# A change to a kernel

A Trainium2 kernel in raw Bass. Each change is traced through the code before it is run; then its result is given, and at the end why.

## The inputs

From the reference program:

~~~python
D_MODEL = 1024
BATCH = 1
SEQ = 1024
DEPTH = 1
MLA_HEADS = 8
MLA_NOPE = 64
MLA_ROPE = 32
MLA_V = 64
MLA_QK = MLA_NOPE + MLA_ROPE
MLA_Q_RANK = 256
MLA_KV_RANK = 128
RET_HEADS = 4
RET_DK = 64
RET_DV = 128
CHUNK = 128
Q_BLOCK = 128
D_FF = 4 * D_MODEL
ROPE_BASE = 10000.0
EPS = 1e-5
MLA_WIDTH = MLA_HEADS * MLA_V
RET_WIDTH = RET_HEADS * RET_DV
MIX_WIDTH = MLA_WIDTH + RET_WIDTH
ALPHA = (2.0 * DEPTH) ** 0.25
BETA = (8.0 * DEPTH) ** -0.25
IN_SPLITS = (MLA_Q_RANK, MLA_KV_RANK, MLA_ROPE,
             RET_HEADS * RET_DK, RET_HEADS * RET_DK, RET_WIDTH, RET_WIDTH)
IN_WIDTH = sum(IN_SPLITS)
IN_OFFSETS = tuple(int(v) for v in np.cumsum(IN_SPLITS)[:-1])
CHUNK_2 = 64
MEM_LEN = 256
EPS_2 = 1e-6
DA_HEADS = 4
DA_QK_DIM = D_MODEL // 16
DA_V_DIM = 2 * DA_QK_DIM
DA_QK_COLS = DA_HEADS * 2 * DA_QK_DIM
DA_WIDTH = DA_HEADS * DA_V_DIM
GLA_HEADS = 4
GLA_K_DIM = D_MODEL // 16
GLA_V_DIM = D_MODEL // 8
GLA_QK_COLS = GLA_HEADS * GLA_K_DIM
GLA_GATE_RANK = 16
def setup_inputs(seed=0):
    out = dict(first_inputs(seed))
    for name, value in second_inputs(seed + 1).items():
        if name != "x":
            out[name + "_2"] = value
    return out
def setup_inputs(seed=0):
    import zlib
    import numpy as np
    out = dict(_drawn_inputs(seed))
    spreads = {}
    factors = {'mla_q_norm': 8.0,
     'w_uq': 3.151,
     'mla_kv_norm': 5.114,
     'ret_gn_g': 4.909,
     'ret_gn_b': 5.673,
     'da_q_norm_2': 3.379,
     'da_k_norm_2': 3.148,
     'da_out_norm_2': 3.391,
     'gla_out_norm_2': 3.862,
     'norm_cross_2': 5.33,
     'norm_mem_2': 7.755,
     'cross_q_norm_2': 6.221,
     'cross_k_norm_2': 8.0,
     'b_group_2': 47.416,
     'b_expert_2': 33.08,
     'norm_ffn_2': 8.0}
    for name, (base, spread) in spreads.items():
        noise = np.random.default_rng([zlib.crc32(name.encode()), seed]).standard_normal(out[name].shape)
        drawn = base * np.exp(spread * noise) if base else spread * noise
        out[name] = __import__('jax').numpy.asarray(drawn.astype(out[name].dtype))
    for name, factor in factors.items():
        out[name] = (out[name] * factor).astype(out[name].dtype)
    return out
~~~

## The kernel

This version passes the check below. Parts that the changes do not touch are left out, as marked.

~~~python
import itertools
import math
from contextlib import ExitStack
import numpy as np
import concourse.bass as bass
from concourse import mybir
F32 = mybir.dt.float32
F32R = mybir.dt.float32r
I32 = mybir.dt.int32
U32 = mybir.dt.uint32
BF16 = mybir.dt.bfloat16
ALU = mybir.AluOpType
# ... lines 13 to 59 left out
    def up(self):
        self.n += self.by
        return self.h
# ... lines 63 to 68 left out
        assert all(h is not self.h for h, _ in self.pool)
# ... lines 70 to 77 left out
    def wait_ge(self, h, v):
        if v > self.seen.get(id(h), 0):
            self.eng.wait_ge(h, v)
            self.seen[id(h)] = v
def program(nc, X, out, cst, scr):
    ctx = ExitStack()
    with ctx:
# ... lines 85 to 93 left out
        PS = ctx.enter_context(nc.psum_tensor("PS", [128, 8, 512], F32))
        pe, dve, act, gps, sp = nc.tensor, nc.vector, nc.scalar, nc.gpsimd, nc.sync
        P, V, A, G, S = Waits(pe), Waits(dve), Waits(act), Waits(gps), Waits(sp)
# ... lines 97 to 112 left out
        vs, as_, gs = by_dve("dve_step"), by_act("act_step"), by_pool("pool_step")
# ... lines 114 to 123 left out
        def slot(i, n=1):
            if i < 2:
                return XR[:, i * SL:(i + n) * SL]
            return area[1][:, (i - 2) * SL:(i - 2 + n) * SL]
        def C(name):
            a, n = CONSTS[name]
            return CT[:, a:a + n]
        def mm(o, pairs, start=True, stop=True):
            for n, (l, r) in enumerate(pairs):
                ins = pe.matmul(o, l, r, start=(start and n == 0), stop=(stop and n == len(pairs) - 1), skip_group_check=True)
            return ins
# ... lines 135 to 139 left out
        def tr(o, i):
            k = i.shape[0]
            return pe.transpose(o, i, C("ident")[0:k, 0:k])
        st_at = [0]
        st_names = {}
        def st(name, n):
            if name not in st_names:
                st_names[name] = (st_at[0], n)
                st_at[0] += n
                assert st_at[0] <= 1280, st_at
            a, m = st_names[name]
            assert m == n
            return ST[:, a:a + n]
# ... lines 153 to 160 left out
        def h4(ap):
            return ap.rearrange("p (h n) -> p h n", h=4)
        def b4(ap, n, parts=128):
            return ap.unsqueeze(2).to_broadcast([parts, ap.shape[1], n])
        bank = [(vs.h, 0)] * 8
# ... lines 166 to 232 left out
        def act_setup():
            A.wait_ge(*c_in[1])
            act.activation(ce, cc, ACT.Exp, scale=-1.0).then_inc(ce_ok.up(), 1)
        def act_lambda():
            A.wait_ge(*lam_ok[1])
            act.activation(le, ls, ACT.Exp).then_inc(le_ok.up(), 1)
# ... lines 239 to 256 left out
        def pe_setup():
# ... lines 258 to 262 left out
            tr(PS[:, 7, 128:136], POSR).then_inc(cols_pe.up(), 1)
# ... lines 264 to 289 left out
        def pe_lambda():
            P.wait_ge(*nl_ok[1])
            P.wait_ge(*cols_ok[1])
            mm(PS[:, 7, 0:1], [(C("one")[0:1, :], nl1)]).then_inc(nl_mm.up(), 1)
# ... lines 294 to 296 left out
        def dve_angles():
            V.wait_ge(*cst_in[1])
            V.wait_ge(*cols_ok[1])
            for t in range(8):
                dve.tensor_scalar(RA[:, t, :], C("inv"), posf[:, t:t + 1], None, ALU.mult).then_inc(vs.up(), 1)
# ... lines 302 to 464 left out
        bank[0], bank[1], bank[2], bank[3] = fm_ev[13], fm_ev[14], fm_ev[15], fm_ev[16]
        bank[4], bank[5], bank[6], bank[7] = mod_row[3], mod_row[2], mod_ok[1], cols_ok[1]
# ... lines 467 to 550 left out
        aq_w, aq_mm, ar_ok = by_dve("aq_w"), by_pe("aq_mm"), by_dve("ar_ok")
# ... lines 552 to 571 left out
        def pe_ada_unit(u):
# ... lines 573 to 578 left out
            mm(PS[64:65, ROW_BANK[t], 256 * h:256 * h + 256], [(C("one")[:, 0:1], AS[u % 2])]).then_inc(aq_mm.up(), 1)
# ... lines 580 to 605 left out
        bank[0], bank[1], bank[2], bank[3] = lat_cp[5], lat_cp[6], lat_cp[7], lat_cp[8]
        bank[5], bank[7] = ar_ok[2], nlam_ok[1]
# ... lines 608 to 622 left out
        r_qk, r_v, r_g, r_tq, r_tk, r_s, r_c, r_kv, r_in = (
            by_pe(n) for n in ("r_qk", "r_v", "r_g", "r_tq", "r_tk", "r_s", "r_c", "r_kv", "r_in"))
# ... lines 625 to 699 left out
        def act_ret():
            A.wait_ge(*cst2_in[1])
            A.wait_ge(*kr_ok[1])
            for t in range(8):
# ... lines 704 to 716 left out
                act.activation(SG[:, t, :], PS[:, 2, :], ACT.Exp, scale=-1.0).then_inc(r_eg.up(), 1)
# ... lines 718 to 724 left out
        def dve_ret():
# ... lines 726 to 731 left out
            for t in range(8):
# ... lines 733 to 739 left out
                dve.tensor_tensor(h4(KZ), h4(RQK[:, 256:512]), b4(C("zet"), 64), ALU.mult).then_inc(r_kz.up(), 1)
# ... lines 741 to 744 left out
                dve.tensor_tensor(SC, PS[:, 5, :], C("dec"), ALU.mult).then_inc(r_sc.up(), 1)
# ... lines 746 to 748 left out
                dve.tensor_tensor(s4, s4, b4(C("gc")[0:64, :], 128, 64), ALU.mult).then_inc(vs.up(), 1)
# ... lines 750 to 753 left out
                dve.tensor_tensor(o3, h4(PS[:, 6, :]), b4(C("xi"), 128), ALU.mult).then_inc(r_xi.up(), 1)
# ... lines 755 to 781 left out
        bank[0], bank[1], bank[2], bank[3] = rq_cp[8], rv_cp[8], r_silu[8], r_sta[8]
        bank[4], bank[5], bank[6], bank[7] = rk_ev[8], r_sc[8], r_xi[8], r_add[8]
# ... lines 784 to 817 left out
        def act_lat_turn():
# ... lines 819 to 823 left out
            for n, (c, th) in enumerate(LT):
# ... lines 825 to 827 left out
                act.activation(o, PS[:, n % 2, :], ACT.Copy, scale=sc).then_inc(lt_ev.up(), 1)
# ... lines 829 to 851 left out
        bank[0], bank[1] = lt_ev[5], lt_ev[6]
# ... lines 853 to 856 left out
        for g in range(2):
# ... lines 858 to 888 left out
            def act_turn_heads(t):
                A.wait_ge(*m_tq[t + 1])
                act.copy(QT[0:96, :, 128 * t:128 * t + 128], h4(PS[0:96, 2, :])).then_inc(m_qt.up(), 1)
            def act_heads():
# ... lines 893 to 896 left out
                for t in range(8):
                    QTM, KTM = TM[t % 2]
                    b0 = 4 * (t % 2)
                    k3 = h4(PS[:, b0 + 1, :])
# ... lines 901 to 903 left out
                    act.copy(QTM[:, :, 0:64], h4(PS[:, b0, 0:384])[:, :, 0:64]).then_inc(as_.up(), 1)
                    A.wait_ge(*m_k[t + 1])
                    act.copy(KTM[:, :, 0:64], k3[:, :, 0:64]).then_inc(as_.up(), 1)
                    act.copy(KTM[:, :, 64:96], KR[:, t, :].unsqueeze(1).to_broadcast([128, 4, 32])).then_inc(as_.up(), 1)
                    act.copy(h4(VA[:, t, :]), k3[:, :, 64:128]).then_inc(m_va.up(), 1)
# ... lines 909 to 913 left out
                if g == 0:
                    A.wait_ge(*cs_ok[1])
                    act.activation(ce, ce, ACT.Exp).then_inc(as_.up(), 1)
                act_turn_heads(7)
            def dve_turn_heads(t):
                V.wait_ge(*m_tk[t + 1])
                dve.tensor_copy(KT[0:96, :, 128 * t:128 * t + 128], h4(PS[0:96, 3, :])).then_inc(m_kt.up(), 1)
# ... lines 921 to 1012 left out
            def dve_att():
                for n in range(NI + 2):
                    if n < NI:
# ... lines 1016 to 1021 left out
                        dve.tensor_tensor(d, d, C("caus"), ALU.add).then_inc(vs.up(), 1)
# ... lines 1023 to 1059 left out
        def project(tag, x_mm, wd, src, scale_of, areas, first_load, pe_ready, act_ready, dve_ready, dve_evac, evac_done,
# ... lines 1061 to 1115 left out
            def act_project():
                act_ready()
                for m in range(16):
                    th, c = m // 8, order[m % 8]
                    A.wait_ge(*x_tr[m + 1])
                    act.activation(xh3[:, c, 512 * th:512 * th + 512], PS[:, m % 4, :], ACT.Copy,
                                   scale=scale_of(c)).then_inc(x_hi.up(), 1)
# ... lines 1123 to 1171 left out
        def pe_late_mod():
            P.wait_ge(*modr_in[1])
            P.wait_ge(*bank[3])
            tr(PS[:, 3, 0:16], MODR).then_inc(mod2_tr.up(), 1)
# ... lines 1176 to 1206 left out
        QB = [CSN[:, 0:512], C("dec")]
# ... lines 1208 to 1216 left out
        ss8 = st("ss8", 8)
# ... lines 1218 to 1226 left out
        nb8 = st("nb8", 8)
# ... lines 1228 to 1243 left out
        def pe_ff_turn(th, cs):
            for c in cs:
# ... lines 1246 to 1248 left out
                for u in range(4):
                    ins = tr(PS[:, 4 * th + c % 4, 128 * u:128 * u + 128], XRES[:, 4 * th + u, 128 * c:128 * c + 128])
                ins.then_inc(f_tr.up(), 1)
        def act_ff_turn(th, cs):
            A.wait_ge(*ab2_ok[1])
            A.wait_ge(*wo_mm[24 if th == 0 else 32])
            for c in cs:
# ... lines 1256 to 1259 left out
                act.activation(QB[m % 2], ps, ACT.Identity, scale=A2[:, c:c + 1], bias=B2[:, c:c + 1]).then_inc(f_q.up(), 1)
                act.activation(XHH[:, c, 512 * th:512 * th + 512], ps, ACT.Identity, scale=A2[:, c:c + 1],
                               bias=B2[:, c:c + 1]).then_inc(f_hi.up(), 1)
        def dve_ff_turn(th, cs):
            for c in cs:
                m = 8 * th + c
                o = (slice(None), c, slice(512 * th, 512 * th + 512))
# ... lines 1267 to 1277 left out
        F1 = [(cc, fb, th) for th in range(2) for cc in range(2) for fb in range(2)]
# ... lines 1279 to 1281 left out
        def pe_ff():
            for g in range(8):
                for m, (cc, fb, th) in enumerate(F1):
# ... lines 1285 to 1292 left out
                    mm3(PS[:, m % 4, :], [(wh[:, k, 128 * fb:128 * fb + 128], wl[:, k, 128 * fb:128 * fb + 128],
# ... lines 1294 to 1305 left out
        def pe_u_turn(th):
            P.wait_ge(*u_ok[4 * th + 4])
            for c in range(8):
                P.wait_ge(*(u_done(8 * th + c - 3) if 8 * th + c >= 4 else f1_sq[61 + c]))
                for u_ in range(4):
                    ins = tr(PS[:, c % 4, 128 * u_:128 * u_ + 128], U[:, 4 * th + u_, 128 * c:128 * c + 128])
# ... lines 1312 to 1317 left out
        def act_ff():
            for g in range(8):
# ... lines 1320 to 1322 left out
                for m, (cc, fb, th) in enumerate(F1):
# ... lines 1324 to 1335 left out
                    act.copy(HHH[:, 2 * cc + fb, 512 * th:512 * th + 512], QB[q % 2]).then_inc(f1_hi.up(), 1)
# ... lines 1337 to 1339 left out
            for t in range(8):
                act_ln_std(t, ln2_var, ln2_std)
                A.wait_ge(*ln2_nb[t + 1])
                act.activation(XRES[:, t, :], XRES[:, t, :], ACT.Identity, scale=rst[:, t:t + 1],
                               bias=nb8[:, t:t + 1]).then_inc(ln2_done.up(), 1)
                if t == 5:
                    for c in range(8):
                        A.wait_ge(*u_tr[c + 1])
                        act.activation(XT[:, c, 0:512], PS[:, c % 4, :], ACT.Copy, scale=nm[:, c:c + 1]).then_inc(xt3_a.up(), 1)
# ... lines 1349 to 1351 left out
        def act_rms(t, sq, ms, std):
            s_ = ss8[:, t:t + 1]
            act.activation(U[:, t, :], XRES[:, t, :], ACT.Square, accum_out=s_).then_inc(sq.up(), 1)
# ... lines 1355 to 1358 left out
        def act_u(t):
# ... lines 1360 to 1362 left out
            act.activation(U[:, t, :], XRES[:, t, :], ACT.Square, accum_out=s_).then_inc(um_sq.up(), 1)
            A.wait_ge(*um_sq[t + 1])
            act.activation(s_, s_, ACT.Sqrt, scale=1.0 / 1024, bias=epsc[:, 1:2]).then_inc(um_std.up(), 1)
            A.wait_ge(*um_r[t + 1])
            act.activation(U[:, t, :], XRES[:, t, :], ACT.Copy, scale=s_).then_inc(u_ok.up(), 1)
# ... lines 1368 to 1378 left out
        def dve_ff():
            for g in range(8):
# ... lines 1381 to 1383 left out
                for m, (cc, fb, th) in enumerate(F1):
                    q = 8 * g + m
                    o = (slice(None), 2 * cc + fb, slice(512 * th, 512 * th + 512))
# ... lines 1387 to 1479 left out
        bank[3] = mod_ok[2]
# ... lines 1481 to 1492 left out
        bank[4], bank[5], bank[6], bank[7] = f2_ev[125], f2_ev[126], f2_ev[127], f2_ev[128]
# ... lines 1494 to 1497 left out
        close(wu_in, wk_in, gng_in, gnb_in)
        wi2 = X["w_in_2"][0]
        WQK2, WV2, WG2 = (kmajor(s, wi2[:, a:a + 512]) for s, a in ((8, 1536), (7, 2048), (6, 2560)))
# ... lines 1501 to 1508 stand in the diff
        g_qk, g_gr = by_pe("g_qk"), by_pe("g_gr")
        gq_a, gq_v, gr_one, gr_ok = by_act("gq_a"), by_dve("gq_v"), by_dve("gr_one"), by_dve("gr_ok")
        def sp_gla():
# ... lines 1512 to 1524 left out
        LA, KE, LB = bc(2)[:, 0:256], bc(2)[:, 256:512], bc(2)[:, 512:768]
        g_z, g_l, g_v, g_kt, g_pp, g_pf, g_u0, g_u1, g_g, g_o = (
            by_pe("gla_" + n) for n in ("z", "l", "v", "kt", "pp", "pf", "u0", "u1", "g", "o"))
        a_ln, a_ee, a_ep, a_en, a_el, a_vg, a_ke, a_sq, a_eg = (
            by_act("gla_" + n) for n in ("ln", "ee", "ep", "en", "el", "vg", "ke", "sq", "eg"))
        v_la, v_k4, v_k3, v_k2, v_past, v_fut, v_q1, v_at0, v_at, v_s1, v_s0, v_ss, v_sg, v_go, v_eld = (
            by_dve("gla_" + n) for n in ("la", "k4", "k3", "k2", "past", "fut", "q1", "at0", "at", "s1", "s0", "ss",
                                         "sg", "go", "eld"))
        def pe_gate(t):
            P.wait_ge(*gw_in[2])
            P.wait_ge(*gr_ok[1 + t // 4])
            P.wait_ge(*(a_ke[t] if t else u_done(15)))
            mm(PS[:, 2, 0:256], [(GR[:, 128 * t:128 * t + 128], GW)]).then_inc(g_z.up(), 1)
        def act_gate(t):
# ... lines 1539 to 1542 left out
            act.activation(LB, LB, ACT.Exp, scale=-1.0).then_inc(as_.up(), 1)
            A.wait_ge(*as_.last)
            act.activation(LB, LB, ACT.Ln, bias=1.0).then_inc(a_ln.up(), 1)
        def dve_gate(t):
            V.wait_ge(*a_ln[t + 1])
            V.wait_ge(*g_l[3 * t])
# ... lines 1549 to 1557 stand in the diff
            P.wait_ge(*gqk_in[1])
            for n, (th, fb) in enumerate(GQK):
                if n == 4:
                    pe_gate_rows(0)
                    pe_u_turn(1)
                    P.wait_ge(*u_done(15))
                    P.wait_ge(*u_done(16))
                    P.wait_ge(*gr_ok[1])
# ... lines 1566 to 1577 stand in the diff
            for n, (th, fb) in enumerate(GQK):
                if n == 4:
                    for c in range(0, 8, 2):
# ... lines 1581 to 1589 stand in the diff
            V.wait_ge(*gr_one[1])
            V.wait_ge(*g_gr[th + 1])
            dve.tensor_copy(GR[0:16, 512 * th:512 * th + 512], PS[0:16, 4 + 2 * th, :]).then_inc(gr_ok.up(), 1)
        def dve_gla_in():
# ... lines 1594 to 1597 left out
            for n, (th, fb) in enumerate(GQK):
                if n == 4:
                    dve_gate_rows(0)
                    for c in range(1, 8, 2):
# ... lines 1602 to 1610 stand in the diff
        sp_gla()
        pool_gla()
        pe_gla_in()
# ... lines 1614 to 1629 stand in the diff
        DXL0, DWL, DXH, DXL, DWH = (x[:, :] for x in layout(
            ("DPAD0", 2 * SL, F32), ("DWL", SL, F32R), ("DPAD1", SL, F32), ("DXH", 2 * SL, F32R),
            ("DXL", 2 * SL, F32R), ("DWH", SL, F32R),
            rows=[("DPADR", SL, F32), ("DXL0", SL, F32R)]) if "PAD" not in x.name)
# ... lines 1634 to 1652 left out
        def act_dcut(i):
            A.wait_ge(*dw_in[i % 2][i // 2 + 1])
            if i == 0:
                A.wait_ge(*v_s1[8])
            elif i == 1:
                A.wait_ge(*v_go[7])
# ... lines 1659 to 1666 left out
        def dx_at(k):
            th, c = DX_ORDER[k]
            return slice(None), c, slice(512 * th, 512 * th + 512)
# ... lines 1670 to 1680 left out
        def pe_gla():
            for t in range(8):
                xt = [XT[:, k, 128 * t:128 * t + 128] for k in range(8)]
# ... lines 1684 to 1719 stand in the diff
                    pe_gate(t + 1)
# ... lines 1721 to 1748 stand in the diff
                act.copy(KE, PS[:, 2, 0:256]).then_inc(a_ke.up(), 1)
                if t < 7:
                    act_gate(t + 1)
                else:
                    act_dcut(0)
                    act_dx(0, 4)
                if t == 7:
                    A.wait_ge(*g_g[8])
# ... lines 1757 to 1763 stand in the diff
                A.wait_ge(*v_go[t])
                act.activation(SGS[t], PS[:, 1, :], ACT.Exp, scale=-1.0).then_inc(a_eg.up(), 1)
        def dve_gla_out(t):
            V.wait_ge(*a_sq[t + 1])
# ... lines 1768 to 1776 stand in the diff
            V.wait_ge(*gr_ok[2])
            V.wait_ge(*u_tr[16])
            dve.memset(AT, 0.0).then_inc(gz_ok.up(), 1)
            dve.memset(SS0, 0.0).then_inc(gz_ok.up(), 1)
            V.wait_ge(*gz_ok[2])
# ... lines 1782 to 1817 stand in the diff
                    V.wait_ge(*v_go[7])
                    dve_dcut(0)
# ... lines 1820 to 1829 stand in the diff
        pe_gla()
# ... lines 1831 to 1837 stand in the diff
        DQ = slot(2).rearrange("p (h n) -> p h n", h=4)
        DK = slot(3).rearrange("p (h n) -> p h n", h=4)
        DV = slot(8).rearrange("p (t n) -> p t n", t=8)
        DQT = [bc(0)[:, 256 * i:256 * i + 256] for i in range(4)]
        DSQ = [bc(1)[:, 256 * i:256 * i + 256] for i in range(4)]
        dss = st("dss", 16)
        daq8, daq8_ok = st("daq8", 1), by_dve("daq8_ok")
# ... lines 1845 to 1851 stand in the diff
        def sp_da():
            for i in range(2, 6):
# ... lines 1854 to 1862 stand in the diff
        def pe_da():
            for k_, (i, t) in enumerate(DA_STEPS):
                hh, ll = (dhalf(x, i).rearrange("p (k n) -> p k n", k=8) for x in (DWH, DWL))
                P.wait_ge(*dw_lo[i + 1])
                P.wait_ge(*dx_lo[8 * (t // 4) + 8])
                P.wait_ge(*(da_bank_done(k_ - 4) if k_ >= 4 else bank[DB[k_]]))
                mm3(PS[:, DB[k_ % 4], 0:256], [(DX3H[:, k, 128 * t:128 * t + 128], DX3L[k // 4][:, k % 4, 128 * t:128 * t + 128],
# ... lines 1870 to 1872 left out
        def act_da_turn(k):
            i, t = DA_STEPS[k]
            h0 = 2 * (i % 2)
            A.wait_ge(*d_tr[k + 1])
# ... lines 1877 to 1883 stand in the diff
            A.wait_ge(*g_o[8])
            for k_, (i, t) in enumerate(DA_STEPS):
                if 2 <= k_ < 34:
# ... lines 1887 to 1891 left out
                if i >= 4:
                    act.copy(DV[:, t, 256 * (i - 4):256 * (i - 4) + 256], PS[:, DB[k_ % 4], 0:256]).then_inc(dv_ok.up(), 1)
                else:
# ... lines 1895 to 1897 left out
                    act.activation(DSQ[k_ % 4], PS[:, DB[k_ % 4], 0:256], ACT.Square).then_inc(dsq_ok.up(), 1)
# ... lines 1899 to 1902 left out
        def dve_da():
            dve.tensor_scalar(daq8, cols["daq"], 64.0 ** -0.5, None, ALU.mult).then_inc(daq8_ok.up(), 1)
            dve_dcut(1)
            for k_, (i, t) in enumerate(DA_STEPS):
# ... lines 1907 to 1913 left out
                if i == 4:
                    o3 = h4(GO[:, t, :])
                    dve.tensor_tensor(o3, o3, b4(gss[:, 4 * t:4 * t + 4], 128), ALU.mult).then_inc(gon_ok.up(), 1)
                if i < 4:
# ... lines 1918 to 1927 left out
                    dve.tensor_tensor(quarters(DQT[k_ % 4]), quarters(PS[:, DB[k_ % 4], 0:256]), b4(d4, 64),
                                      ALU.mult).then_inc(dn_ok.up(), 1)
                if t == 0 and 1 <= i < 5:
                    dve_dcut(i + 1)
        sp_da()
# ... lines 1933 to 1941 stand in the diff
        PC = [s1_[:, 0:1024], s1_[:, 1024:2048]]
        PT2 = [s1_[:, 2048:3072], s1_[:, 3072:4096]]
        dos = st("dos", 32).rearrange("p (t h) -> p t h", t=8)
# ... lines 1945 to 1953 left out
        dag = st("dag", 1)
# ... lines 1955 to 1979 left out
        mss = st("mss", 2)
        SQC = bc(0)
        mem_in, mem_sq, mem_std, mem_ok = fetched("mem_in"), by_act("mem_sq"), by_act("mem_std"), by_dve("mem_ok")
        def act_mem():
            A.wait_ge(*mem_in[1])
            for t in range(2):
                A.wait_ge(*mem_sq.last)
                act.activation(SQC, MEM[:, t, :], ACT.Square, accum_out=mss[:, t:t + 1]).then_inc(mem_sq.up(), 1)
            A.wait_ge(*mem_sq[2])
            act.activation(mss, mss, ACT.Sqrt, scale=1.0 / 1024, bias=epsc[:, 1:2]).then_inc(mem_std.up(), 1)
# ... lines 1990 to 1999 left out
        def pe_da_att():
            P.wait_ge(*dqk_ok[32])
            P.wait_ge(*dv_ok[16])
            for n in range(NI + 2):
                if n < NI:
# ... lines 2005 to 2013 left out
                    for m in range(2):
                        mm(sflat(n, m)[:, nk - 128:nk], [(C("ident"), C("chm"))], start=False).then_inc(da_s.up(), 1)
                if 1 <= n <= NI:
# ... lines 2017 to 2020 left out
                    for j in range(min(i + 1, 4)):
                        ins = tr(PS[:, 4, 128 * j:128 * j + 128], PC[k % 2][:, 128 * j:128 * j + 128])
                    ins.then_inc(da_t0.up(), 1)
                    if i >= 4:
                        P.wait_ge(*(da_pt1[long_before(k)] if long_before(k) else bank[5]))
                        for j in range(4, i + 1):
                            ins = tr(PS[:, 5, 128 * j - 512:128 * j - 384], PC[k % 2][:, 128 * j:128 * j + 128])
# ... lines 2028 to 2036 left out
        def act_da_std(a, b):
            A.wait_ge(*da_sq[b])
            act.activation(dosf[:, a:b], dosf[:, a:b], ACT.Sqrt, scale=1.0 / 128, bias=epsc[:, 1:2]).then_inc(dos_std.up(), 1)
        def act_da_att():
            A.wait_ge(*d_mm[48])
            for n in range(NI + 3):
                if n < NI:
                    nk = 128 * (ITEMS[n][1] + 1)
                    for m in range(2):
# ... lines 2046 to 2049 left out
                        act.activation(PB1[n % 2][m][:, 0:nk], sflat(n, m)[:, 0:nk], ACT.Exp, bias=bi,
                                       accum_out=rs).then_inc(da_e.up(), 1)
                if n >= 3:
# ... lines 2053 to 2057 left out
                    act.activation(SQD, PS[:, 6 + k % 2, 0:128], ACT.Square, scale=da_sm(k, 0)[3],
# ... lines 2059 to 2074 left out
        def dve_da_normed(t):
            V.wait_ge(*dos_ok[1 + t // 4])
            V.wait_ge(*da_ev[4 * t + 4])
            dve.tensor_tensor(h4(DO[:, t, :]), h4(DO[:, t, :]), b4(dos[:, t, :], 128), ALU.mult).then_inc(don_ok.up(), 1)
        def dve_da_att():
            V.wait_ge(*d_mm[48])
            dve.tensor_scalar(dag, cols["daon"], 0.8, None, ALU.mult).then_inc(dag_ok.up(), 1)
            for n in range(NI + 3):
# ... lines 2083 to 2100 left out
                if n < NI:
                    nk = 128 * (ITEMS[n][1] + 1)
                    c2, pc = st(f"c2{n % 2}", 1), PC[n % 2][:, 0:nk]
# ... lines 2104 to 2132 left out
        bank[0] = bank[1] = bank[2] = bank[3] = da_e[2 * NI]
        bank[4], bank[5], bank[6], bank[7] = da_pt0[NI], da_pt1.last, da_ev[NI - 1], da_ev[NI]
        close(d_tr, dsq_ok, dstd_ok, dqk_ok, dv_ok, gstd_ok, dms_ok, dn_ok, gms_ok, grs_ok)
        close(g_v, g_g, g_o, a_el, a_vg, a_ke, v_q1, v_at, v_s1, v_s0, v_sg, v_go, dw_hi, dx_hi, dw_lo, dx_lo)
        close(a_ee, a_eg, a_sq, v_ss)
        close(daq8_ok, da_r, da_s, da_t0, da_t1, da_sq, da_b, da_c)
        MIX2 = [DO, GO]
# ... lines 2140 to 2194 left out
        css = st("css", 4)
# ... lines 2196 to 2223 left out
        def ck_turn(k):
            P.wait_ge(*kn_ok[k + 1])
            P.wait_ge(*(ck_ok[2 * k] if k else bank[6]))
            for c in range(4):
                ins = tr(PS[:, 6, 128 * c:128 * c + 128], KTM2[k % 2][:, 128 * c:128 * c + 128])
            ins.then_inc(ck_tr.up(), 1)
        def pe_ckv():
            P.wait_ge(*mem_ok[2])
            for c in range(8):
                P.wait_ge(*(mt_ok[c - 3] if c >= 4 else bank[c]))
                for t in range(2):
                    ins = tr(PS[:, c % 4, 128 * t:128 * t + 128], MEM[:, t, 128 * c:128 * c + 128])
# ... lines 2236 to 2248 left out
        def ck_evict(k):
            n, t = divmod(k, 2)
            A.wait_ge(*ck_tr[k + 1])
            for dc in range(2):
                act.activation(CK[:, 4 * dc + 2 * n:4 * dc + 2 * n + 2, 128 * t:128 * t + 128],
                               PS[:, 6, :].rearrange("p (h d n) -> p h d n", h=2, d=2)[:, :, dc, :], ACT.Copy,
                               scale=cols["ckn"][:, dc:dc + 1]).then_inc(ck_ok.up(), 1)
        def act_ckv():
            A.wait_ge(*wo2_mm[32])
            for c in range(8):
                A.wait_ge(*mt_tr[c + 1])
                act.activation(MEMT[:, c, :], PS[:, c % 4, 0:256], ACT.Copy,
                               scale=cols["nmem"][:, c:c + 1]).then_inc(mt_ok.up(), 1)
# ... lines 2262 to 2303 left out
        def act_ux(m):
# ... lines 2305 to 2307 left out
            act.activation(CXH3[:, c, :], PS[:, m % (4, 2)[th], :], ACT.Copy, scale=ncr[:, c:c + 1]).then_inc(ux_hi.up(), 1)
# ... lines 2309 to 2405 left out
        def act_cross():
# ... lines 2407 to 2413 left out
            for t in range(8):
                for dc in range(2):
                    A.wait_ge(*cq_tr[2 * t + dc + 1])
                    A.wait_ge(*cs_mm[t])
                    act.activation(CQT[:, dc, :, :], h4(PS[:, 2 + dc, :]), ACT.Copy,
                                   scale=cols["cqn"][:, dc:dc + 1]).then_inc(cqt_ok.up(), 1)
# ... lines 2420 to 2448 left out
        def dve_cross():
# ... lines 2450 to 2452 left out
            for t in range(8):
# ... lines 2454 to 2465 left out
                for m in range(2):
                    V.wait_ge(*cp_tr[2 * t + m + 1])
                    V.wait_ge(*co_mm[t])
                    dve.tensor_copy(CPT[:, m, :, :], h4(PS[:, 6 + m, :])).then_inc(cpt_ok.up(), 1)
# ... lines 2470 to 2475 left out
        bank[0] = bank[1] = cq_ok[8]
        bank[2], bank[3], bank[4], bank[5] = cqt_ok[15], cqt_ok[16], cp_ok[32], cp_ok[32]
        bank[6] = bank[7] = co_ok[8]
# ... lines 2479 to 2662 left out
        def act_rows(e, j):
            for hf in range(2):
# ... lines 2665 to 2667 left out
                act.copy(MXH[j % 2][:, 4 * hf:4 * hf + 4, :], h4(PS[:, hf, :])).then_inc(e.x_hi.up(), 1)
        def dve_rows(e, j):
            for hf in range(2):
                V.wait_ge(*e.x_hi[2 * j + hf + 1])
                o = (slice(None), slice(4 * hf, 4 * hf + 4), slice(None))
                dve.tensor_tensor(MXL[j % 2][o], h4(PS[:, hf, :]), MXH[j % 2][o].bitcast(F32), ALU.subtract).then_inc(
# ... lines 2674 to 2875 left out
        def dve_one_hot(o, i_, n, op):
            step().tensor_tensor(o, io[:, 0:n].unsqueeze(1).to_broadcast([128, i_.shape[1], n]), bt(i_, n), op).then_inc(vs.up(), 1)
# ... lines 2878 to 2891 left out
        def act_route():
            A.wait_ge(*ge_in[1])
            act.activation(ge, ge, ACT.Exp).then_inc(ge_ok.up(), 1)
            A.wait_ge(*dd_in[1])
            act.activation(dd, dd, ACT.Exp).then_inc(dd_ok.up(), 1)
        def dve_choose(a, b, known):
# ... lines 2898 to 2901 left out
            for t in range(a, b, 2):
                pair = PS[:, 2 if t < 4 else 3 if t < 6 else 4, 128 * (t % 4):128 * (t % 4) + 256]
                dve.tensor_tensor(LG[:, t:t + 2, :], pair.rearrange("p (t n) -> p t n", t=2)[:, :, 0:36],
                                  BR.unsqueeze(1).to_broadcast([128, 2, 36]), ALU.add).then_inc(vs.up(), 1)
# ... lines 2906 to 2918 left out
        def dve_route():
            V.wait_ge(*co2_mm[32])
            dve.tensor_copy(SUB, C("su")).then_inc(vs.up(), 1)
            dve.tensor_copy(ONEB, C("one")).then_inc(vs.up(), 1)
            dve.tensor_scalar(T16, C("tok"), C("tok")[:, 0:1], 1.0 / 128, ALU.subtract, ALU.mult).then_inc(vs.up(), 1)
# ... lines 2924 to 2928 left out
            dve.tensor_scalar(RBV[:, :, 0:32], OH, C("tok")[:, 0:1], None, ALU.mult).then_inc(vs.up(), 1)
            dve.tensor_tensor(RBV[:, :, 32:64].rearrange("p (k t) n -> p k t n", k=2),
                              OH.rearrange("p (k t) n -> p k t n", k=2),
                              T16.unsqueeze(1).unsqueeze(3).to_broadcast([128, 2, 8, 32]), ALU.mult).then_inc(vs.up(), 1)
# ... lines 2933 to 2938 left out
            for k in range(0, 16, 8):
                dve.tensor_tensor(PH[:, k:k + 8, :], io.unsqueeze(1).to_broadcast([128, 8, 128]),
                                  rk[:, k:k + 8].unsqueeze(2).to_broadcast([128, 8, 128]), ALU.is_equal).then_inc(ph_ok.up(), 1)
# ... lines 2942 to 2991 left out
        def pool_over_blocks():
# ... lines 2993 to 3002 left out
            gstep().tensor_tensor(prod, OH, os_.unsqueeze(1).to_broadcast(BX), ALU.mult).then_inc(gs.up(), 1)
# ... lines 3004 to 3009 left out
        def dve_over_rows():
            V.wait_ge(*blk_ok[1])
            V.wait_ge(*gs_mm[1])
            dve.tensor_tensor(PH2, io.unsqueeze(1).to_broadcast([128, 16, 128]),
                              rkm.unsqueeze(2).to_broadcast([128, 16, 128]), ALU.is_equal).then_inc(vs.up(), 1)
            full = prod.rearrange("p k n -> p (k n)")[:, 0:480].rearrange("p (j e) -> p j e", j=NOVF)
            dve.tensor_tensor(full, io[:, 0:NOVF].unsqueeze(2).to_broadcast([128, NOVF, 32]),
                              SC_[1][:, 16:48].unsqueeze(1).to_broadcast([128, NOVF, 32]), ALU.is_ge).then_inc(vs.up(), 1)
            dve.tensor_tensor(EQ2, io[:, 0:NOVF].unsqueeze(1).to_broadcast([128, 16, NOVF]),
                              blk.unsqueeze(2).to_broadcast([128, 16, NOVF]), ALU.is_equal).then_inc(eq2_ok.up(), 1)
# ... lines 3020 to 3024 left out
        def pool_over_rows():
            G.wait_ge(*eq2_ok[1])
            gps.tensor_scalar(RB2[:, :, 0:NOVF], EQ2, C("tok")[:, 0:1], None, ALU.mult).then_inc(ov_in.up(), 1)
            gps.tensor_tensor(RB2[:, :, NOVF:2 * NOVF].rearrange("p (k t) n -> p k t n", k=2),
                              EQ2.rearrange("p (k t) n -> p k t n", k=2),
                              T16.unsqueeze(1).unsqueeze(3).to_broadcast([128, 2, 8, NOVF]), ALU.mult).then_inc(ov_in.up(), 1)
            for i in range(3):
                gps.tensor_tensor(RB2[:, :, NOVF * (2 + i):NOVF * (3 + i)], EQ2,
                                  GTP[i].unsqueeze(2).to_broadcast([128, 16, NOVF]), ALU.mult).then_inc(ov_in.up(), 1)
# ... lines 3034 to 3096 left out
        P, V, A, G, S = outside
# ... lines 3098 to 3116 left out
~~~

## The check

Each version is built for the chip and then run in the instruction-level simulator with its race detector on. The run must end, and the outputs must be finite and agree with the reference within bounds. A version can fail by a data race, a semaphore race, a deadlock, NaN or inf, wrong values, a read of memory that it has not written, or a refusal by the build. The simulator fills memory that was never written with NaN and refuses most reads of bytes that still belong to an earlier tile.

## Change 1, to the kernel above

~~~diff
--- before.py
+++ after.py
@@ -1501,8 +1501,8 @@
         x_rows = scr[0].rearrange("(t p) d -> p t d", p=128)
         WGR = st("wgr", 128).rearrange("p (k n) -> p k n", k=8)
         GW = bc(1)[0:17, 512:768]
-        GQ = slot(9)[0:64, :].rearrange("p (h n) -> p h n", h=4)
-        GK = slot(10)[0:64, :].rearrange("p (h n) -> p h n", h=4)
+        GQ = slot(9)[:, 0:2048].rearrange("p (h n) -> p h n", h=2)
+        GK = slot(10)[:, 0:2048].rearrange("p (h n) -> p h n", h=2)
         GR = bc(0)[0:17, :]
         gqk_in, gv_in, gg_in, x_out = (landed(n) for n in ("gqk_in", "gv_in", "gg_in", "x_out"))
         wgr_in, gw_in = fetched("wgr_in"), fetched("gw_in")
@@ -1549,9 +1549,11 @@
             dve.scalar_tensor_tensor(out=LA, in0=PS[:, 2, 0:256], scalar=0.0, in1=LB, op0=ALU.min,
                                      op1=ALU.subtract).then_inc(v_la.up(), 1)
         GQK = [(th, fb) for th in range(2) for fb in range(4)]
+        def gq_done(n):
+            return (gq_v if n % 2 else gq_a)[n // 2 + 1]
         def pe_gate_rows(th):
             P.wait_ge(*wgr_in[1])
-            P.wait_ge(*gq_v[1 + 6 * th])
+            P.wait_ge(*gq_done(6 * th))
             mm(PS[0:16, 4 + 2 * th, :], [(WGR[:, k, :], XT[:, k, 512 * th:512 * th + 512])
                                      for k in range(8)]).then_inc(g_gr.up(), 1)
         def pe_gla_in():
@@ -1566,12 +1568,12 @@
                 if n == 6:
                     pe_gate(0)
                 P.wait_ge(*u_done(8))
-                P.wait_ge(*(gq_v[n - 3] if n >= 4 else bank[4 + fb]))
+                P.wait_ge(*(gq_done(n - 4) if n >= 4 else bank[4 + fb]))
                 mm(PS[:, 4 + fb, :], [(WQK2[0][:, k, 128 * fb:128 * fb + 128], XT[:, k, 512 * th:512 * th + 512])
                                       for k in range(8)]).then_inc(g_qk.up(), 1)
             pe_gate_rows(1)
         def gq_dst(th, fb):
-            return GQ if fb < 2 else GK, 0.125 if fb < 2 else 1.0, 2 * (fb % 2), slice(512 * th, 512 * th + 512)
+            return (GQ if fb < 2 else GK)[:, fb % 2, 512 * th:512 * th + 512], 0.125 if fb < 2 else 1.0
         def act_gla_in():
             A.wait_ge(*f2_mm[128])
             A.wait_ge(*fc_lo[32])
@@ -1581,9 +1583,10 @@
                         A.wait_ge(*u_tr[9 + c])
                         act.activation(XT[:, c, 512:1024], PS[:, c % 4, :], ACT.Copy, scale=nm[:, c:c + 1]).then_inc(
                             xt3_a.up(), 1)
-                dst, scl, h0, cs_ = gq_dst(th, fb)
-                A.wait_ge(*g_qk[n + 1])
-                act.activation(dst[:, h0, cs_], PS[0:64, 4 + fb, :], ACT.Copy, scale=scl).then_inc(gq_a.up(), 1)
+                if n % 2 == 0:
+                    dst, scl = gq_dst(th, fb)
+                    A.wait_ge(*g_qk[n + 1])
+                    act.activation(dst, PS[:, 4 + fb, :], ACT.Copy, scale=scl).then_inc(gq_a.up(), 1)
                 if n == 5:
                     act_gate(0)
         def dve_gate_rows(th):
@@ -1602,9 +1605,10 @@
                         V.wait_ge(*u_tr[9 + c])
                         dve.tensor_scalar(XT[:, c, 512:1024], PS[:, c % 4, :], nm[:, c:c + 1], None,
                                           ALU.mult).then_inc(xt3_v.up(), 1)
-                dst, scl, h0, cs_ = gq_dst(th, fb)
-                V.wait_ge(*gq_a[n + 1])
-                dve.tensor_scalar(dst[:, h0 + 1, cs_], PS[64:128, 4 + fb, :], scl, None, ALU.mult).then_inc(gq_v.up(), 1)
+                if n % 2:
+                    dst, scl = gq_dst(th, fb)
+                    V.wait_ge(*g_qk[n + 1])
+                    dve.tensor_scalar(dst, PS[:, 4 + fb, :], scl, None, ALU.mult).then_inc(gq_v.up(), 1)
                 if n == 6:
                     dve_gate(0)
             dve_gate_rows(1)
@@ -1614,16 +1618,25 @@
         act_gla_in()
         dve_gla_in()
         bank[0], bank[1], bank[2], bank[3] = xt3_a[11], xt3_v[3], xt3_a[12], xt3_v[4]
-        bank[4], bank[5], bank[6], bank[7] = gq_v[5], gq_v[6], gr_ok[2], gq_v[8]
+        bank[4], bank[5], bank[6], bank[7] = gq_done(4), gq_done(5), gr_ok[2], gq_done(7)
         R6 = slot(8)
-        EL, EP, EN, EE = (R6[0:64, 512 * i:512 * i + 512] for i in range(4))
-        K2, K3, SS0, SS1 = (R6[0:64, 512 * i:512 * i + 512] for i in range(4, 8))
+        EL, EP, EN, EE = (R6[:, 256 * i:256 * i + 256] for i in range(4))
+        K2, K3, SS0, SS1 = (R6[:, 256 * i:256 * i + 256] for i in range(4, 8))
         Q1, Q2, Q3, K4 = EL, EP, EN, EE
-        ELD = st("eld", 8)[0:64, :].rearrange("p (h c) -> p h c", h=4)
+        ELD = st("eld", 4).rearrange("p (h c) -> p h c", h=2)
         AT, SQ = bc(3)[:, 0:512], bc(3)[:, 512:1024]
         VG = bc(1)[:, 0:512]
-        MPI = C("mp").bitcast(I32).unsqueeze(1).to_broadcast([128, 4, 128])
-        MFI = C("mf").bitcast(I32).unsqueeze(1).to_broadcast([128, 4, 128])
+        MPI, MFI = (C(n).bitcast(I32).unsqueeze(1).unsqueeze(1).to_broadcast([128, 2, 2, 128]) for n in ("mp", "mf"))
+        def h2(ap):
+            return ap.rearrange("p (h n) -> p h n", h=2)
+        def by_pair(ap):
+            return ap.rearrange("p (h b n) -> p h b n", h=2, b=2)
+        def in_banks(a):
+            return PS[:, 6:8, a:a + 256].rearrange("p b (h n) -> p h b n", h=2)
+        def head(x, h, a=0, b=128):
+            return x[64 * (h % 2):64 * (h % 2) + 64, 128 * (h // 2) + a:128 * (h // 2) + b]
+        def of_head(h, a=0):
+            return PS[:, 6 + h % 2, a + 128 * (h // 2):a + 128 * (h // 2) + 128]
         gss = st("gss", 32)
         SGS = [slot(4)[:, 3584:4096]] * 7 + [bc(3)[:, 0:512]]
         GO = slot(5).rearrange("p (t n) -> p t n", t=8)
@@ -1684,36 +1697,35 @@
                 P.wait_ge(*v_la[t + 1])
                 for k3, freed in enumerate((a_el, v_s1, v_s0)):
                     P.wait_ge(*(freed[t] if t else bank[3 + k3]))
-                    for h in range(4):
-                        ins = mm(PS[0:64, 3 + k3, 128 * h:128 * h + 128],
-                                 [(LA[:, 64 * h:64 * h + 64], C("tri")[:, 128 * k3:128 * k3 + 128])])
+                    for hp in range(2):
+                        ins = mm(PS[:, 3 + k3, 128 * hp:128 * hp + 128],
+                                 [(LA[:, 128 * hp:128 * hp + 128], C("tri")[:, 128 * k3:128 * k3 + 128])])
                     ins.then_inc(g_l.up(), 1)
                 P.wait_ge(*gv_in[1])
                 P.wait_ge(*(a_vg[t] if t else bank[0]))
                 mm(PS[:, 0, :], [(xt[k], WV2[0][:, k, :]) for k in range(8)]).then_inc(g_v.up(), 1)
                 P.wait_ge(*v_k4[t + 1])
-                for h in range(4):
-                    ins = tr(PS[:, 2, 64 * h:64 * h + 64], K4[:, 128 * h:128 * h + 128])
+                for hp in range(2):
+                    ins = tr(PS[:, 2, 128 * hp:128 * hp + 128], K4[:, 128 * hp:128 * hp + 128])
                 ins.then_inc(g_kt.up(), 1)
                 P.wait_ge(*v_past[t + 1])
-                P.wait_ge(*(v_go[t] if t else bank[6]))
+                for freed in ((v_go[t],) if t else (bank[6], bank[7])):
+                    P.wait_ge(*freed)
                 for h in range(4):
-                    ins = mm(PS[:, 6, 128 * h:128 * h + 128], [(K2[:, 128 * h:128 * h + 128], Q2[:, 128 * h:128 * h + 128])])
+                    ins = mm(of_head(h), [(head(K2, h), head(Q2, h))])
                 ins.then_inc(g_pp.up(), 1)
                 P.wait_ge(*v_fut[t + 1])
-                P.wait_ge(*(v_at[t] if t else bank[7]))
                 for h in range(4):
-                    ins = mm(PS[:, 7, 128 * h:128 * h + 128], [(K3[:, 128 * h:128 * h + 128], Q3[:, 128 * h:128 * h + 128])])
+                    ins = mm(of_head(h, 256), [(head(K3, h), head(Q3, h))])
                 ins.then_inc(g_pf.up(), 1)
                 P.wait_ge(*a_ke[t + 1])
                 P.wait_ge(*a_vg[t + 1])
                 P.wait_ge(*a_en[t + 1])
                 for h in range(4):
-                    ins = mm(PS[0:64, 4, 128 * h:128 * h + 128], [(KE[0:64, 64 * h:64 * h + 64], VG[0:64, 128 * h:128 * h + 128])])
+                    ins = mm(head(PS[:, 4, :], h), [(KE[0:64, 64 * h:64 * h + 64], VG[0:64, 128 * h:128 * h + 128])])
                 ins.then_inc(g_u0.up(), 1)
                 for h in range(4 if t < 7 else 0):
-                    ins = mm(PS[0:64, 5, 128 * h:128 * h + 128],
-                             [(KE[64:128, 64 * h:64 * h + 64], VG[64:128, 128 * h:128 * h + 128])])
+                    ins = mm(head(PS[:, 5, :], h), [(KE[64:128, 64 * h:64 * h + 64], VG[64:128, 128 * h:128 * h + 128])])
                 if t < 7:
                     ins.then_inc(g_u1.up(), 1)
                 if t < 7:
@@ -1721,28 +1733,28 @@
                 P.wait_ge(*gg_in[1])
                 P.wait_ge(*(v_sg[t] if t else bank[1]))
                 mm(PS[:, 1, :], [(xt[k], WG2[0][:, k, :]) for k in range(8)]).then_inc(g_g.up(), 1)
+                P.wait_ge(*v_at[t + 1])
                 for h in range(4):
-                    P.wait_ge(*v_at[t + 1])
-                    mm(PS[:, 6, 128 * h:128 * h + 128], [(AT[:, 128 * h:128 * h + 128], VG[:, 128 * h:128 * h + 128])])
-                    P.wait_ge(*v_q1[t + 1])
-                    mm(PS[0:64, 6, 128 * h:128 * h + 128], [(Q1[:, 128 * h:128 * h + 64], SS0[:, 128 * h:128 * h + 128])],
-                       start=False)
-                    P.wait_ge(*v_s1[t + 1])
-                    ins = mm(PS[64:128, 6, 128 * h:128 * h + 128],
-                             [(Q1[:, 128 * h + 64:128 * h + 128], SS1[:, 128 * h:128 * h + 128])], start=False)
+                    mm(of_head(h), [(AT[:, 128 * h:128 * h + 128], VG[:, 128 * h:128 * h + 128])], start=(h < 2))
+                P.wait_ge(*v_q1[t + 1])
+                for h in range(4):
+                    mm(of_head(h)[0:64, :], [(head(Q1, h, 0, 64), head(SS0, h))], start=False)
+                P.wait_ge(*v_s1[t + 1])
+                for h in range(4):
+                    ins = mm(of_head(h)[64:128, :], [(head(Q1, h, 64, 128), head(SS1, h))], start=False)
                 ins.then_inc(g_o.up(), 1)
         def act_gla():
             A.wait_ge(*gz_ok[2])
             for t in range(8):
                 A.wait_ge(*g_l[3 * t + 3])
                 A.wait_ge(*g_kt[t])
-                act.activation(EE, PS[0:64, 5, :], ACT.Exp).then_inc(a_ee.up(), 1)
+                act.activation(EE, PS[:, 5, 0:256], ACT.Exp).then_inc(a_ee.up(), 1)
                 A.wait_ge(*g_pp[t])
-                act.activation(EP, PS[0:64, 4, :], ACT.Exp).then_inc(a_ep.up(), 1)
+                act.activation(EP, PS[:, 4, 0:256], ACT.Exp).then_inc(a_ep.up(), 1)
                 A.wait_ge(*g_pf[t])
-                act.activation(EN, PS[0:64, 4, :], ACT.Exp, scale=-1.0).then_inc(a_en.up(), 1)
+                act.activation(EN, PS[:, 4, 0:256], ACT.Exp, scale=-1.0).then_inc(a_en.up(), 1)
                 A.wait_ge(*g_o[t])
-                act.activation(EL, PS[0:64, 3, :], ACT.Exp).then_inc(a_el.up(), 1)
+                act.activation(EL, PS[:, 3, 0:256], ACT.Exp).then_inc(a_el.up(), 1)
                 A.wait_ge(*g_v[t + 1])
                 act.copy(VG, PS[:, 0, :]).then_inc(a_vg.up(), 1)
                 A.wait_ge(*g_kt[t + 1])
@@ -1757,7 +1769,7 @@
                     act_dx(4, 8)
                 A.wait_ge(*g_o[t + 1])
                 A.wait_ge(*v_ss[t])
-                act.activation(SQ, PS[:, 6, :], ACT.Square).then_inc(a_sq.up(), 1)
+                act.activation(by_pair(SQ), in_banks(0), ACT.Square).then_inc(a_sq.up(), 1)
                 if t == 7:
                     act_dx(8, 16)
                 A.wait_ge(*g_g[t + 1])
@@ -1768,9 +1780,9 @@
             dve.tensor_reduce(gss[:, 4 * t:4 * t + 4], h4(SQ), AX, ALU.add).then_inc(v_ss.up(), 1)
             dve_silu(SGS[t], PS[:, 1, :], a_eg[t + 1], v_sg)
             V.wait_ge(*v_sg[t + 1])
-            dve.tensor_tensor(GO[:, t, :], SGS[t], PS[:, 6, :], ALU.mult).then_inc(v_go.up(), 1)
+            dve.tensor_tensor(by_pair(GO[:, t, :]), by_pair(SGS[t]), in_banks(0), ALU.mult).then_inc(v_go.up(), 1)
         def dve_gla():
-            V.wait_ge(*gq_a[8])
+            V.wait_ge(*gq_a[4])
             x2_done(V, 6)
             x2_done(V, 7)
             V.wait_ge(*g_qk[8])
@@ -1782,36 +1794,35 @@
             for t in range(8):
                 gq, gk = GQ[:, :, 128 * t:128 * t + 128], GK[:, :, 128 * t:128 * t + 128]
                 V.wait_ge(*a_ee[t + 1])
-                dve.tensor_tensor(h4(K4), gk, h4(EE), ALU.mult).then_inc(v_k4.up(), 1)
+                dve.tensor_tensor(h2(K4), gk, h2(EE), ALU.mult).then_inc(v_k4.up(), 1)
                 V.wait_ge(*a_ep[t + 1])
                 V.wait_ge(*g_pf[t])
-                dve.tensor_tensor(h4(K3), gk, h4(EP), ALU.mult).then_inc(v_k3.up(), 1)
+                dve.tensor_tensor(h2(K3), gk, h2(EP), ALU.mult).then_inc(v_k3.up(), 1)
                 V.wait_ge(*a_en[t + 1])
                 V.wait_ge(*g_pp[t])
-                dve.tensor_tensor(h4(K2), gk, h4(EN), ALU.mult).then_inc(v_k2.up(), 1)
+                dve.tensor_tensor(h2(K2), gk, h2(EN), ALU.mult).then_inc(v_k2.up(), 1)
                 V.wait_ge(*v_k2[t + 1])
                 V.wait_ge(*v_k3[t + 1])
-                dve.tensor_tensor(h4(Q2), gq, h4(EP), ALU.mult).then_inc(v_past.up(), 1)
-                dve.tensor_tensor(h4(Q3), gq, h4(EN), ALU.mult).then_inc(v_fut.up(), 1)
+                dve.tensor_tensor(h2(Q2), gq, h2(EP), ALU.mult).then_inc(v_past.up(), 1)
+                dve.tensor_tensor(h2(Q3), gq, h2(EN), ALU.mult).then_inc(v_fut.up(), 1)
                 V.wait_ge(*a_el[t + 1])
                 V.wait_ge(*v_s0[t])
-                dve.tensor_copy(ELD, h4(EL)[:, :, 63:128:64]).then_inc(v_eld.up(), 1)
+                dve.tensor_copy(ELD, h2(EL)[:, :, 63:128:64]).then_inc(v_eld.up(), 1)
                 V.wait_ge(*v_eld[t + 1])
-                dve.tensor_tensor(h4(Q1), gq, h4(EL), ALU.mult).then_inc(v_q1.up(), 1)
-                V.wait_ge(*g_pp[t + 1])
+                dve.tensor_tensor(h2(Q1), gq, h2(EL), ALU.mult).then_inc(v_q1.up(), 1)
+                V.wait_ge(*g_pf[t + 1])
                 V.wait_ge(*g_o[t])
-                dve.copy_predicated(h4(AT), MPI, h4(PS[:, 6, :])).then_inc(v_at0.up(), 1)
+                dve.copy_predicated(by_pair(AT), MPI, in_banks(0)).then_inc(v_at0.up(), 1)
                 V.wait_ge(*v_at0[t + 1])
-                V.wait_ge(*g_pf[t + 1])
-                dve.copy_predicated(h4(AT), MFI, h4(PS[:, 7, :])).then_inc(v_at.up(), 1)
+                dve.copy_predicated(by_pair(AT), MFI, in_banks(256)).then_inc(v_at.up(), 1)
                 if t < 7:
                     dve_gate(t + 1)
                 V.wait_ge(*v_s0[t])
                 V.wait_ge(*g_o[t])
-                dve.tensor_tensor(h4(SS1), h4(SS0), ELD[:, :, 0:1].to_broadcast([64, 4, 128]), ALU.mult).then_inc(vs.up(), 1)
+                dve.tensor_tensor(h2(SS1), h2(SS0), ELD[:, :, 0:1].to_broadcast([128, 2, 128]), ALU.mult).then_inc(vs.up(), 1)
                 V.wait_ge(*vs.last)
                 V.wait_ge(*g_u0[t + 1])
-                dve.tensor_tensor(SS1, SS1, PS[0:64, 4, :], ALU.add).then_inc(v_s1.up(), 1)
+                dve.tensor_tensor(SS1, SS1, PS[:, 4, 0:256], ALU.add).then_inc(v_s1.up(), 1)
                 V.wait_ge(*v_s1[t + 1])
                 if t == 7:
                     V.wait_ge(*v_q1[8])
@@ -1820,10 +1831,10 @@
                     dve_dx(0, 16)
                     break
                 V.wait_ge(*g_o[t + 1])
-                dve.tensor_tensor(h4(SS0), h4(SS1), ELD[:, :, 1:2].to_broadcast([64, 4, 128]), ALU.mult).then_inc(vs.up(), 1)
+                dve.tensor_tensor(h2(SS0), h2(SS1), ELD[:, :, 1:2].to_broadcast([128, 2, 128]), ALU.mult).then_inc(vs.up(), 1)
                 V.wait_ge(*vs.last)
                 V.wait_ge(*g_u1[t + 1])
-                dve.tensor_tensor(SS0, SS0, PS[0:64, 5, :], ALU.add).then_inc(v_s0.up(), 1)
+                dve.tensor_tensor(SS0, SS0, PS[:, 5, 0:256], ALU.add).then_inc(v_s0.up(), 1)
                 dve_gla_out(t)
         sp_dfetch(0)
         sp_dfetch(1)
@@ -1831,7 +1842,7 @@
         act_gla()
         dve_gla()
         bank[0], bank[2], bank[3] = a_vg[8], a_ke[8], a_el[8]
-        bank[4], bank[5], bank[7] = v_s1[8], a_ee[8], v_at[8]
+        bank[4], bank[5] = v_s1[8], a_ee[8]
         close(f1_mm, f2_mm, u_tr, fc_lo, g_qk, g_gr, gq_a, gq_v, gr_one, gr_ok, xt3_a, xt3_v, u_ok, x2_p, x2_v)
         close(g_z, g_l, g_kt, g_pp, g_pf, g_u0, g_u1, a_ln, a_ep, a_en)
         close(v_la, v_k4, v_k3, v_k2, v_past, v_fut, v_at0, v_eld, gz_ok)
@@ -1845,7 +1856,7 @@
         d_tr, dsq_ok, dstd_ok, dqk_ok, dv_ok, gstd_ok = (
             by_pe("d_tr"), by_act("dsq_ok"), by_act("dstd_ok"), by_act("dqk_ok"), by_act("dv_ok"), by_act("gstd_ok"))
         dms_ok, dn_ok, gms_ok, grs_ok, gon_ok = (by_dve(n) for n in ("dms_ok", "dn_ok", "gms_ok", "grs_ok", "gon_ok"))
-        DB = (0, 2, 3, 7)
+        DB = (0, 2, 3, 5)
         DA_STEPS = [(i, t) for i in range(6) for t in range(8)]
         def quarters(ap):
             return ap.rearrange("p (h n) -> p h n", h=4)
@@ -1854,9 +1865,9 @@
                 sp_dfetch(i)
         def pe_da_turn(k):
             P.wait_ge(*dn_ok[k + 1])
-            P.wait_ge(*(dqk_ok[k - 1] if k >= 2 else bank[4 + k]))
+            P.wait_ge(*(dqk_ok[k] if k else bank[4]))
             for h in range(2):
-                ins = tr(PS[:, 4 + k % 2, 128 * h:128 * h + 128], DQT[k % 4][:, 128 * h:128 * h + 128])
+                ins = tr(PS[:, 4, 128 * h:128 * h + 128], DQT[k % 4][:, 128 * h:128 * h + 128])
             ins.then_inc(d_tr.up(), 1)
         def da_bank_done(k):
             return dn_ok[k + 1] if k < 32 else dv_ok[k - 31]
@@ -1877,7 +1888,7 @@
             A.wait_ge(*dx_lo[16])
             A.wait_ge(*daq8_ok[1])
             act.activation((DQ, DK)[i // 2][:, h0:h0 + 2, 128 * t:128 * t + 128],
-                           PS[:, 4 + k % 2, 0:256].rearrange("p (h n) -> p h n", h=2), ACT.Copy,
+                           PS[:, 4, 0:256].rearrange("p (h n) -> p h n", h=2), ACT.Copy,
                            scale=(daq8, cols["dak"])[i // 2]).then_inc(dqk_ok.up(), 1)
         def act_da():
             act_dcut(1)
@@ -1933,9 +1944,9 @@
         pe_da()
         act_da()
         dve_da()
-        bank[0], bank[2], bank[3], bank[7] = dv_ok[13], dv_ok[14], dv_ok[15], dv_ok[16]
-        bank[1], bank[6] = v_sg[8], v_go[8]
-        bank[4], bank[5] = dqk_ok[31], dqk_ok[32]
+        bank[0], bank[2], bank[3], bank[5] = dv_ok[13], dv_ok[14], dv_ok[15], dv_ok[16]
+        bank[1], bank[6], bank[7] = v_sg[8], v_go[8], v_go[8]
+        bank[4] = dqk_ok[32]
         DO = slot(6).rearrange("p (t n) -> p t n", t=8)
         s9, s1_ = slot(9), slot(1)
         PB1 = [[s9[:, 0:1024], s9[:, 1024:2048]], [s9[:, 2048:3072], s9[:, 3072:4096]]]
~~~

### Trace

1. Hunks in order.
 - GQ and GK become 128 partitions by two pairs by 1024 in slots 9 and 10.
 - `gq_done(n)` is new. ACT evicts even n and DVE odd n, so gq_a and gq_v end at 4 each instead of 8.
 - R6 tiles become [128,256], ELD becomes 2x2 per partition, and helpers `h2`, `by_pair`, `in_banks`, `head`, `of_head` appear.
 - `pe_gla`: decay sums and K4 transposes go by pair. Scores and outputs move to banks 6 and 7 by head parity, and the output group is reordered.
 - `act_gla` and `dve_gla` follow the new shapes, and the g_pp wait becomes g_pf.
 - DA: `DB` uses bank 5 instead of 7, `pe_da_turn` uses bank 4 alone, and the bank hand-overs change.

2. Layout of Q and K. n=0..3 are fb=0..3 of th=0. fb 0,1 are Q columns 0:256, so PSUM partition is 64*(h%2)+d and the pair is fb%2. The destination `[:, fb % 2, 512*th:...]` is [128,512], matching `PS[:, 4 + fb, :]`. `head(x,h)` takes partitions 64*(h%2) and columns 128*(h//2): the same layout. The offset 2048 splits as 2 x 1024, so every token has a place.

3. Eviction counts. gq_done(0..7) = a1,v1,a2,v2,a3,v3,a4,v4. At n=4 the PE waits a1, at n=7 it waits v2. Does gate row 0, bank 4, overwrite unread data? It waits gq_done(0)=a1. Row 1, bank 6, waits gq_done(6)=a4. n=4 also waits gr_ok[1]. ACT and DVE now read different banks, so dropping `V.wait_ge(*gq_a[n + 1])` makes no shared-bank read.

4. That removed wait also carried ACT's `f2_mm[128]` and `fc_lo[32]` waits to DVE. Could the first DVE write of GQ (n=1) overtake old readers of slot 9? DVE waits g_qk[2], a PE matmul issued after the f2 matmuls. The Trainium skill, on TensorE, says matmuls complete in program order, so f2_mm[128] is covered. The f2 waits on fc_lo are in lines left out, as are the opening waits of `dve_gla_in`. No printed line shows an uncovered reader.

5. DVE reading its own gq_v writes. The Trainium skill, on VectorE, says queue order does not make such a read safe. At t=0, GK pair 1 came from n=3 (v2). PE waited v2 before n=7, and DVE waits g_qk[8]. For t=4, n=5 (v3) is bank[5], waited before the third t=0 decay product. n=7 (v4) is bank[7], waited before g_pp; DVE waits g_pf[1] in t=0. ACT's a4 is waited directly. Closed.

6. Input-stage progress. ACT skips n=5 and calls `act_gate(0)`, whose g_z comes from `pe_gate(0)` at PE n=6, after product 5. Product 5 needs v1 only. DVE at n=6 runs `dve_gate(0)` after a_ln[1], then evicts n=7; PE reaches n=7 with v2 already given. No cycle.

7. Decay and K4. lhsT `LA[:, 128*hp:+128]` yields 128 partitions, two heads. Exp reads columns 0:256. The transpose puts pair hp at columns 128*hp, so KE columns are 64h+d, as `KE[0:64, 64*h:...]` reads. K4 has 128 partitions, and `tr` picks the full identity.

8. Scores. Do row tiles 0 and 64 write one bank together? Heads 0,2 use operand partitions 0:64 and bank 6; heads 1,3 use 64:128 and bank 7. The Trainium skill, on PSUM, forbids different row tiles sharing a bank at once; here each bank has one. The PF block, columns 256:512, has the same parity. Each start clears bits, not data, so PP survives. DVE waits g_pf[t+1] before reading, so PF writes do not meet its PP read.

9. u0 takes rows 0:64, writing bank 4 at partitions 0:64 or 64:128: one row tile and two column tiles, which the skill allows. u1 has row tile 64 and bank 5. M=64 fits. Bank 4 is free after a_en, and bank 5 after a_ee, which ACT completed before the waited a_en.

10. Accumulation. `start=(h < 2)`: h=0 clears bank 6 and h=1 bank 7 on all 128 partitions. h=2,3 start with clear bits on columns 128:256 and overwrite. Q1/SS0 then adds to partitions 0:64, Q1/SS1 to 64:128. Could a second start wipe a partial sum? None follows the first in either bank. The parity again keeps separate row tiles apart; the full-row AT products come first. AT products wait v_at[t+1], after DVE read both banks.

11. Reuse at the next chunk. g_pp waits v_go[t], whose DVE path already waited a_sq[t], so both readers are done. At t=0 it waits gr_ok[2] and v4. Dropping v_at[t] before g_pf is covered by v_go[t].

12. New access patterns. `in_banks` gives [128,2,2,128], steps 128, 512, 1; pair-first order matches head 2*h+b in `by_pair`. MPI and MFI broadcast to the same shape. Are three free dimensions legal? `dve_route` has a tensor_tensor over "p k t n". The skill gives engine operands 4-D patterns; it states no separate limit for copy_predicated. Each instruction has one PSUM tensor input.

13. State. `h2(EL)[:, :, 63:128:64]` is [128,2,2], as ELD is, needing 4 columns. SS1 and SS0 add [128,256] from banks 4 and 5 in matching layout. SS0 memset covers all 128 partitions and waits g_qk[8], so WQK2 in slot 8 is finished. In-place Q2, Q3 still wait v_k2 and v_k3; EP waits g_pp[t], EN waits g_pf[t]. K2 to SS1 end at column 2048, inside the former 4096.

14. DA. The first four steps use banks 0,2,3,5. Bank 5 has a_ee[8]; u1 is absent at t=7, so that is its last read. Bank 7 is not used here, avoiding the wait for v_go[8]. Turn k writes bank 4 after dqk_ok[k], the read of turn k-1; turn 0 waits v_s1[8]. Can the tighter wait cycle? ACT does turn k-1 at step k+1, before that step's square. It needs d_tr[k], already issued. The PE turn's placement is left out; a turn one or two steps behind its product, after it, would close without a cycle. Steps 44..47 give dv_ok[13..16] to 0,2,3,5; bank 7 gets v_go[8], still open until the later close.

15. No fault is established. The riskiest new access is the shared-bank output accumulation with different row tiles; `start=(h < 2)` and the parity in `of_head` close it. Remaining doubt is the left-out waits, operand dtypes, and the builder's view of the four-dimensional predicated copy. A pass is forecast.

Verdict before the run: it passes the check (chance of passing: 83 in 100).

### Result

The version passed the check. It also gave the right result on a Trainium2 chip.

## Why change 1 passed

A near version failed with a data race:

~~~text
PsumBankConflict: PSUM bank conflict (core 0): DVE READ(PS) and the earlier PE WRITE(PS) both use PSUM bank 6, partitions 0-31, and nothing orders them: the earlier instruction is PE instruction #5581 and engine DVE is only synchronized with PE instructions through #5578.
Prior Instruction I-11265 :  PE Matmult out=[dt.float32@PS_set+3456:[[4096, 128], [1, 128]]] in=[dt.float32@BIG2_set+25216:[[36864, 64], [1, 128]], dt.float32@BIG2_set+25984:[[36864, 64], [1, 128]]] start_tensor_calc=True stop_tensor_calc=True tile_size=(64, 128) tile_position=(0, 0) 
[cut]
~~~

From that version to this one:

~~~diff
--- before.py
+++ after.py
@@ -1811,9 +1811,8 @@
                 V.wait_ge(*v_eld[t + 1])
                 dve.tensor_tensor(h2(Q1), gq, h2(EL), ALU.mult).then_inc(v_q1.up(), 1)
-                V.wait_ge(*g_pp[t + 1])
+                V.wait_ge(*g_pf[t + 1])
                 V.wait_ge(*g_o[t])
                 dve.copy_predicated(by_pair(AT), MPI, in_banks(0)).then_inc(v_at0.up(), 1)
                 V.wait_ge(*v_at0[t + 1])
-                V.wait_ge(*g_pf[t + 1])
                 dve.copy_predicated(by_pair(AT), MFI, in_banks(256)).then_inc(v_at.up(), 1)
                 if t < 7:
@@ -1867,7 +1866,7 @@
         def pe_da_turn(k):
             P.wait_ge(*dn_ok[k + 1])
-            P.wait_ge(*(dqk_ok[k - 1] if k >= 2 else bank[4]))
+            P.wait_ge(*(dqk_ok[k] if k else bank[4]))
             for h in range(2):
-                ins = tr(PS[:, 4, 256 * (k % 2) + 128 * h:256 * (k % 2) + 128 * h + 128], DQT[k % 4][:, 128 * h:128 * h + 128])
+                ins = tr(PS[:, 4, 128 * h:128 * h + 128], DQT[k % 4][:, 128 * h:128 * h + 128])
             ins.then_inc(d_tr.up(), 1)
         def da_bank_done(k):
@@ -1890,5 +1889,5 @@
             A.wait_ge(*daq8_ok[1])
             act.activation((DQ, DK)[i // 2][:, h0:h0 + 2, 128 * t:128 * t + 128],
-                           PS[:, 4, 256 * (k % 2):256 * (k % 2) + 256].rearrange("p (h n) -> p h n", h=2), ACT.Copy,
+                           PS[:, 4, 0:256].rearrange("p (h n) -> p h n", h=2), ACT.Copy,
                            scale=(daq8, cols["dak"])[i // 2]).then_inc(dqk_ok.up(), 1)
         def act_da():
~~~

The easiest place to break is chunk scores sharing a bank. After the change `of_head(h)` and `of_head(h, 256)` put the PP and PF products of one parity in the same bank: 6 for heads 0 and 2, 7 for heads 1 and 3. Before, PP had bank 6 and PF bank 7, so DVE could read PP while PE wrote PF.

`V.wait_ge(*g_pf[t + 1])` ahead of `dve.copy_predicated(by_pair(AT), MPI, in_banks(0))` keeps it right: g_pf rides on the last PF product, so no score write is in flight at either read.

The near version waited only g_pp there and g_pf just before the second copy. Its message shows the gap. The write at PS_set+3456 is 384 past bank 6's start at 3072, which is `of_head(2, 256)`: PF of head 2, PE #5581. DVE was synchronized only through #5578. Counting back from #5581 past the PF products of heads 1 and 0, that is the last PP product, which carries g_pp. The reader is the MPI copy, the only read of bank 6 between the near version's g_pp and g_pf waits. It takes columns 0 to 255, disjoint from the write. The Trainium skill's PSUM rule, which the message enforces, counts by bank and quadrant, not by address, so disjoint columns still collide. The diff also repairs a second sharing of that kind, which the message does not report: `pe_da_turn` wrote alternate halves of bank 4 behind `dqk_ok[k - 1]`, so ACT could still be reading the other half.

Later in the chunk, `start=(h < 2)` leaves one bit-clearing start per bank for the outputs. Removing that limit was not run.

The trace in hindsight. The forecast was right. Step 8 decided it: DVE waits g_pf before its PP read, exactly the wait the near version lacked at that place, though step 15 ranked the output accumulation as riskier.

Incomplete: step 6, "Product 5 needs v1 only". That is the only new wait at n=5, since `Waits` drops the repeated `u_done(8)`, but PE reaches it behind the waits of n=4, among them a1, `u_done(15)`, `u_done(16)` and `gr_ok[1]`. ACT and DVE give these by their own n=4, before ACT's `act_gate(0)`, so no cycle follows.

Step 9 closed bank 5 by ACT order from a_ee to a_en; PE's wait on v_k4[t+1], which DVE issues after a_ee[t+1], closes it too.

Steps 4 and 14 rested on left-out lines: the opening waits of `dve_gla_in` and the place of the PE turn. The pass settles the build's acceptance of the four-dimensional predicated copy and shows no deadlock; the chip run gave the right result too.

To carry over. When a repack puts two products that had separate PSUM banks into one bank and quadrant, check that the first reader waits for the last write of both, or that the later write waits for that reader, even where their columns are disjoint.
